# A change to a kernel

A Trainium2 kernel in raw Bass. Each change is traced through the code before it is run; then its result is given, and at the end why.

## The inputs

From the reference program:

~~~python
D_MODEL = 1024
BATCH = 1
SEQ = 512
DEPTH = 2
HEAD_DIM = 64
D_RNN = D_MODEL // 2
H_RNN = D_RNN // HEAD_DIM
RNN_BLOCK = D_RNN // H_RNN
CONV_W = 4
RG_C = 8.0
H_FOX = (D_MODEL // 2) // HEAD_DIM
FOX_W = H_FOX * HEAD_DIM
H_SB = D_MODEL // HEAD_DIM
SB_W = H_SB * HEAD_DIM
D_FF = 11 * D_MODEL // 4
Q_BLOCK = 128
RMS_EPS = 1e-6
N_EVEN = (DEPTH + 1) // 2
N_ODD = DEPTH // 2
HY_IN = 2 * D_RNN + 3 * FOX_W + H_FOX
HY_MIX = D_RNN + FOX_W
DEPTH_2 = 1
GRID_W = 64
CTX_LEN = 256
CHUNK = 128
RET_HEADS = 4
RET_DK = 128
RET_DV = 128
ML_HEADS = 4
ML_DH = 128
RET_W = RET_HEADS * RET_DK
RET_VW = RET_HEADS * RET_DV
ML_W = ML_HEADS * ML_DH
N_ML_GATES = 4 * ML_HEADS
FFN_HIDDEN = -((-8 * D_MODEL) // (3 * 256)) * 256
ROPE_BASE = 10000.0
EPS = 1e-6
IN_WIDTHS = (RET_W, RET_W, RET_VW, RET_VW, ML_W, ML_W, ML_W, ML_W, N_ML_GATES, D_MODEL, D_MODEL)
IN_COLS = sum(IN_WIDTHS)
_drawn_inputs = setup_inputs
def setup_inputs(seed=0):
    out = dict(first_inputs(seed))
    for name, value in second_inputs(seed + 1).items():
        if name != "x":
            out[name + "_2"] = value
    return out
def setup_inputs(seed=0):
    import zlib
    import numpy as np
    out = dict(_drawn_inputs(seed))
    spreads = {}
    factors = {'rg_gate_b': 8.0,
     'fox_qk_norm': 4.487,
     'b_ada_2': 2.796,
     'norm1_gain_2': 7.507,
     'norm2_gain_2': 8.0,
     'final_gain_2': 2.834}
    for name, (base, spread) in spreads.items():
        noise = np.random.default_rng([zlib.crc32(name.encode()), seed]).standard_normal(out[name].shape)
        drawn = base * np.exp(spread * noise) if base else spread * noise
        out[name] = __import__('jax').numpy.asarray(drawn.astype(out[name].dtype))
    for name, factor in factors.items():
        out[name] = (out[name] * factor).astype(out[name].dtype)
    return out
~~~

## The kernel

This version passes the check below. Parts that the changes do not touch are left out, as marked.

~~~python
from contextlib import ExitStack
import numpy as np
import concourse.bass as bass
from concourse import mybir
P = 128
D, S, SC = 1024, 512, 256
KT = D // P
FF = 2816
FT = FF // P
UNIT = 2048
UC = 256
FOXH, SBH, HD = 8, 16, 64
NH = 4
TB = S // P
# ... lines 15 to 19 left out
_n = 0
for _name, _k in (("ffn0", 8), ("ffn1", 8), ("ffn2", 8), ("ffn3", 8), ("mix0", 8), ("mix1", 8), ("norm1", 8),
                  ("norm2", 8), ("final", 8), ("b_ada", 48), ("conv_w", 16), ("conv_b", 4), ("gate_b", 8),
                  ("soft", 12), ("qk", 2), ("fox_b", 1), ("ml_b", 2), ("cond", 16)):
# ... lines 24 to 30 stand in the diff
U_FFN = [0, 49, 83, 133, 209]
U_HY, U_HYO, U_SB, U_SBO, U_B2, U_B2O = 34, 45, 117, 129, 167, 205
N_UNITS = 243
class Tally:
    def __init__(self, sem):
        self.sem, self.n = sem, 0
    def up(self, k=1):
        self.n += k
        return self.sem, k
    def now(self):
        return self.sem, self.n
# ... lines 42 to 58 left out
def build(nc, A):
    ctx = ExitStack()
    with ctx:
# ... lines 62 to 69 left out
        XT = sb("XT", [P, KT, S])
        HH, HL = sb("HH", [P, KT, S], F32R), sb("HL", [P, KT, S], F32R)
# ... lines 72 to 75 left out
        IDENT, ONES = sb("IDENT", [P, P]), sb("ONES", [P, P])
        EPSC = sb("EPSC", [P, 1])
        SQT, SSACC, RINV = sb("SQT", [P, 2, S]), sb("SSACC", [P, S]), sb("RINV", [P, S])
        HT = sb("HT", [P, 2, S])
        SPT = sb("SPT", [P, 8, 12])
        MOD = sb("MOD", [P, 48, 2])
        CSC = sb("CSC", [P, 3, KT])
        QKG = sb("QKG", [P, 2])
        RCOL = sb("RCOL", [P, TB])
        CS = sb("CS", [P, 16])
        LGS = sb("LGS", [P, 20])
        NGC, GCP, WS = sb("NGC", [P, 8]), sb("GCP", [P, 8]), sb("WS", [P, 8, 2])
        CEX, TE = sb("CEX", [P, 4]), sb("TE", [P, 4])
        SIL, G = HT, SQT
# ... lines 90 to 102 left out
        lead = [("RQ", [P, 4, S], F32), ("MQ", [P, 4, S], F32), ("RK", [P, 4, S], F32), ("RV", [P, TB, 512], F32),
                ("MK", [P, 4, S], F32), ("MV", [P, TB, 512], F32), ("CRK", [P, 2, 512], F32),
                ("CRV", [P, 2, 512], F32), ("CMK", [P, 2, 512], F32), ("CMV", [P, 2, 512], F32)]
        b2 = layout("b2", lead + [("CT", [P, KT, SC], F32), ("HCH", [P, KT, SC], F32R), ("HCL", [P, KT, SC], F32R),
                                  ("ROPE", [P, 2, S], F32), ("SW", [P, 2, S], F32)])
        gr = layout("gr", lead + [("IG", [P, S + SC], F32), ("FG", [P, S + SC], F32)])
        rw = layout("rw", lead + [("CT", [P, KT, SC], F32), ("REL", [P, 896], F32), ("MX", [P, 896], F32), ("POS", [P, S], F32),
                                  ("QF", [P, 2, S], F32), ("SM", [P, TB, S], F32), ("KS", [P, 4, P], F32), ("ST", [P, 2, P], F32)])
        mw = layout("mw", lead + [("MO", [P, 4, S], F32), ("F", [P, S + SC], F32), ("GM", [P, S + SC], F32),
                                  ("AB", [P, S + SC], F32), ("SEL", [P, 8, P], F32), ("GCOL", [P, 6, 36], F32), ("ONE", [P, S], F32),
                                  ("MSK", [P, 2, P], F32), ("KS", [P, 2, 2, P], F32), ("QW", [P, 2, S], F32)])
        ml = layout("ml", lead[:2] + [("W0", [P, TB, S], F32), ("C0", [P, 4, S], F32)] + lead[4:6] + [("W1", [P, TB, S], F32), ("RG", [P, 4, S], F32)])
        po = layout("po", [("MH", [P, KT, S], F32R), ("YH", [P, KT, S], F32R), ("YL", [P, KT, S], F32R), ("ML", [P, KT, S], F32R),
                           ("CT", [P, KT, SC], F32), ("BG", [P, 8, S], F32)])
        def col(name, i=0, n=1, rows=P):
            c = VCOLS[name][0] + i
            return VEC[0:rows, c:c + n]
        def gain_of(name, t):
            return VEC[:, :].rearrange("p (n o) -> p n o", o=1)[:, t + VCOLS[name][0], :]
        def f32(ap):
# ... lines 123 to 129 stand in the diff
            "qk_sq", "qk_ss", "qk_rms", "qk_norm", "f_abs", "f_ln", "c_ready", "c_hi", "c_lo", "fx_const", "sb_const", "sb_sl", "sb_half", "sb_half_out",
            "fx_s", "fx_max", "fx_exp", "fx_p", "fx_t", "fx_pt", "fx_o",
            "sb_z", "sb_ln", "sb_tri", "sb_exp", "sb_o",
            "csq", "css_acc", "css_sum", "crms", "cht", "chh", "ch_ready", "rope_sw", "rope_done",
# ... lines 134 to 138 left out
        T["cond_ready"] = Tally(sem("cond_ready"))
# ... lines 140 to 152 left out
        def LA(m):
            return SPT[:, 6, m:m + 1]
        def LAN(m):
            return SPT[:, 6, 4 + m:5 + m]
        def SQC(t):
            return SQT[:, t % 2, 0:SC]
# ... lines 159 to 173 left out
        def _(sp):
            def load(slot, unit):
                sp.dma_start(RAW[slot][:, :], A["weights"][unit]).then_inc(raw_loaded[slot], 16)
            sp.dma_start(XT[:, :, :], A["x"]).then_inc(*T["x_upd"].up(16))
            load(0, 0)
            load(1, 1)
            with sp.Fori(0, (N_UNITS - 2) // 2) as i:
                for s in range(2):
                    sp.wait_ge(T["w_lo"].sem, 2 * i + s + 1)
                    load(s, 2 * i + s + 2)
            sp.wait_ge(T["w_lo"].sem, N_UNITS - 2)
            load((N_UNITS - 1) % 2, N_UNITS - 1)
            sp.wait_ge(T["ht_ready"].sem, 8 * (N_NORM["final"] - N_LATE) + 8)
            sp.dma_start(A["out"], XT[:, :, :]).then_inc(*T["out_stored"].up(16))
            sp.wait_ge(*T["out_stored"].now())
        @block.gpsimd
        def _(pool):
            def const(dst, src):
                pool.dma_start(dst, src).then_inc(*T["const_in"].up(16))
# ... lines 193 to 198 stand in the diff
                    half(i + ADA_PER * f, 1)
                    pool.wait_ge(T["ada_step"].sem, 16 * i + (16 * ADA_PER * f + 16))
                    half(i + (ADA_PER * f + 1), 0)
                pool.wait_ge(T["ada_step"].sem, 16 * ADA_PER * (f + 1) - 8)
                half(ADA_PER * (f + 1) - 1, 1)
            conditioning(0)
            pool.wait_ge(T["ada_mod"].sem, ADA_PER)
            pool.wait_ge(T["visit_done"].sem, U_HY)
            pool.memset(hy["UP"][:, :, 0:4], 0.0).then_inc(*T["up_clear"].up())
            const(hy["BD"][:, :, :], A["c_gates"])
            const(hy["B64"][:, :], A["c_b64"])
            const(hy["PT"][:, 1, 2, 0:P], A["c_causal"])
# ... lines 211 to 216 stand in the diff
            pool.wait_ge(T["visit_done"].sem, U_B2)
            const(b2["CT"][:, :, :], A["ctx"])
            const(b2["ROPE"][:, :, :], A["c_rope"])
            pool.wait_ge(T["rope_done"].sem, 8)
            pool.wait_ge(T["visit_done"].sem, U_B2 + V_RET)
            const(rw["REL"][:, :], A["c_rel"])
            const(rw["POS"][:, :], A["c_pos"])
            pool.wait_ge(T["rt_out"].sem, 4)
            const(mw["SEL"][:, :, :], A["c_sel_ml"])
            const(mw["MSK"][:, :, :], A["c_msk_ml"])
        @block.scalar
        def _(act):
            st, sm = T["act_step"], T["small"]
# ... lines 230 to 233 left out
            def split(u):
                if u < N_UNITS:
                    act.wait_ge(raw_loaded[u % 2], 16 * (u // 2 + 1))
                    split_hi(u % 2, u - 1 if u >= 2 else None)
            def split_at(base, per, i, off):
# ... lines 239 to 241 left out
                split_hi(u % 2, free if not isinstance(free, int) or free > 0 else None)
            def logs_table():
                act.preload_act_table_set("natural_log_exp_and_others")
            def root_inverse(dst, src, width):
                act.activation(dst, src, ACT.Ln, scale=1.0 / width, bias=EPSC[:, 0:1]).then_inc(*st.up())
                act.wait_ge(*st.now())
                return act.activation(dst, dst, ACT.Exp, scale=-0.5)
            def inverse(m):
                logs_table()
                act.wait_ge(T["ss_sum"].sem, m + 1)
                root_inverse(RINV[:, :], PS[:, 4, :], D).then_inc(*T["rms_ready"].up())
            def high_x(name, t):
                act.activation(HH[:, t, :], XT[:, t, :], ACT.Copy, scale=gain_of(name, t)).then_inc(*T["hh_ready"].up())
            def norm(m, shift=None):
# ... lines 256 to 258 left out
                for kt in range(KT):
                    act.wait_ge(T["ht_ready"].sem, 8 * (m - N_LATE) + kt + 1)
                    if shift is None:
                        ins = act.activation(HH[:, kt, :], HT[:, kt % 2, :], ACT.Copy)
# ... lines 263 to 269 stand in the diff
                    norm(m_, shift)
                def high_g(i):
                    act.wait_ge(T["g_mul"].sem, 22 * n + 2 * i + 2)
                    for m in range(2):
                        last = act.activation(GH[:, 2 * i + m, :], G[:, m, :], ACT.Copy)
                    last.then_inc(*T["gh_ready"].up())
                def pair(i, first):
                    split_at(u0, 2, i, 1)
# ... lines 278 to 283 stand in the diff
                        act.wait_ge(T["visit_done"].sem, 2 * i + v0 + 1)
                    for m in range(2):
                        if late:
                            act.wait_ge(T["a_ready"].sem, 2 * i + (22 * n + m + 1))
                        act.activation(SIL[:, m, :], SIL[:, m, :] if late else PS[:, m, :], ACT.Silu).then_inc(*T["silu_ready"].up())
                pair(0, True)
                with act.Fori(1, FFN_IN // 2) as i:
                    pair(i, False)
                high_g(FFN_IN // 2 - 1)
                residual(RES[f"ffn{n}"], u0 + FFN_IN, 3, n < 4, ("mix0", "ffn2", "mix1", None, None)[n])
            def residual(r, u0, chunks, loop, then=None):
                def group(i, j):
                    for c in range(chunks):
                        if not (isinstance(i, int) and u0 + chunks * (2 * i + j) + c + 1 >= N_UNITS):
                            split_at(u0, 2 * chunks, i, chunks * j + c + 1)
                    act.wait_ge(T["ss_acc"].sem, 4 * i + (8 * (r + 1) + 2 * j))
                    act.wait_ge(T["x_upd"].sem, 4 * i + (X0 + 8 * r + 2 * j + 2))
                    for m in range(2 * (then is not None)):
                        high_x(then, 4 * i + (2 * j + m))
                    for m in range(2):
                        act.activation(SQT[:, m, :], XT[:, 4 * i + 2 * j + m, :], ACT.Square).then_inc(*T["sq_ready"].up())
                if loop:
                    with act.Fori(0, 2) as i:
# ... lines 307 to 312 left out
            def feat(dst, i, b, func=ACT.Copy, scale=1.0):
                for m in range(2):
                    last = act.activation(dst[:, 2 * i + m, :], PS[:, b + m, :], func, scale=scale)
                return last
            def tok(dst, i, b, blocks=TB, scale=1.0):
                for t in range(0, blocks, 2):
                    last = act.activation(dst[:, t:t + 2, UC * i:UC * i + UC],
# ... lines 320 to 342 stand in the diff
                for m in range(4):
                    act.wait_ge(T["rg_mm"].sem, 4 * g + m + 1)
                    act.activation(dst[:, m, :], PS[:, m, :], ACT.Sigmoid, bias=col("gate_b", 4 * g + m)).then_inc(*T["rg_sig"].up())
            def squares(t0):
                act.wait_ge(T["evac"].sem, 4 if t0 < 4 else 6)
                for t in (t0, t0 + 1):
# ... lines 349 to 351 left out
                    act.activation(SQT[:, t % 2, :], src, ACT.Square).then_inc(*T["qk_sq"].up())
            def roots(t0):
                logs_table()
                for t in (t0, t0 + 1):
# ... lines 356 to 360 left out
                    root_inverse(HT[:, t % 2, :], PS[:, t % 2, :], HD).then_inc(*T["qk_rms"].up())
# ... lines 362 to 372 left out
            act.wait_ge(*T["rg_sig"].now())
            act.wait_ge(T["xc_ready"].sem, 4)
            for m in range(4):
                act.activation(hy["UP"][:, m, 0:S], hy["R"][:, m, :], ACT.Exp, scale=LA(m)).then_inc(*st.up())
            act.wait_ge(*st.now())
            for m in range(4):
                act.activation(hy["R"][:, m, :], hy["R"][:, m, :], ACT.Tanh, scale=LAN(m)).then_inc(*T["rg_at"].up())
# ... lines 380 to 398 left out
            act.activation(fa, fa, ACT.Exp, scale=-1.0).then_inc(*st.up())
            act.wait_ge(*st.now())
            act.activation(fa, fa, ACT.Ln, bias=1.0).then_inc(*T["f_ln"].up())
            act.wait_ge(T["const_in"].sem, 16 * 4)
# ... lines 403 to 433 left out
            act.wait_ge(T["const_in"].sem, 16 * 7)
            for n, name in enumerate(("TRI", "NONE", "MASK")):
                act.activation(sbm[name][:, :], sbm["W"][:, 0, P * n:P * n + P], ACT.Copy)
            act.activation(sbm["EYE"][:, :], IDENT[:, :], ACT.Copy).then_inc(*T["sb_const"].up())
            def sb_logs(h):
# ... lines 439 to 443 left out
                act.wait_ge(*st.now())
                act.activation(E, E, ACT.Exp, scale=-1.0).then_inc(*st.up())
                act.wait_ge(*st.now())
                act.activation(E, E, ACT.Ln, bias=1.0).then_inc(*T["sb_ln"].up())
            def sb_weights(h):
                act.wait_ge(T["sb_tri"].sem, h + 1)
                if h == 0:
                    act.wait_ge(*T["sb_const"].now())
                if h >= 2:
                    act.wait_ge(T["sb_o"].sem, h - 1)
                act.activation(sbm["W"][:, h % 2, :], zs(h)[:, 0:1280], ACT.Exp).then_inc(*T["sb_exp"].up())
# ... lines 455 to 480 left out
            def take(k):
                (name, i), b = B2_VISITS[k][1], bank(k)
                act.wait_ge(T["visit_done"].sem, U_B2 + k + 1)
                if name in ("rq", "rk"):
                    scale = P ** -0.5 if name == "rk" else 1.0
# ... lines 486 to 504 left out
                else:
                    kind, scale = B2_VISITS[k][0], P ** -0.5 if name in ("crk", "mk", "cmk") else 1.0
# ... lines 507 to 512 left out
            for k in range(V_RET):
                if k == 2:
                    act.wait_ge(T["const_in"].sem, 16 * 9)
                    act.wait_ge(T["ss_acc"].sem, 8 * (N_NORM["norm1"] + 1))
                    for t in range(KT):
                        if t >= 2:
                            act.wait_ge(T["css_acc"].sem, t - 1)
                        act.activation(SQC(t), b2["CT"][:, t, :], ACT.Square).then_inc(*T["csq"].up())
# ... lines 521 to 532 left out
            for h in range(NH):
                act.wait_ge(T["rt_e"].sem, h + 1)
                act.activation(rw["MX"][:, :], rw["MX"][:, :], ACT.Exp).then_inc(*T["rt_x"].up())
                if h:
                    retained(h - 1)
                act.activation(rw["QF"][:, 0, :], rw["POS"][:, :], ACT.Exp, scale=LGS[:, h:h + 1]).then_inc(*T["rt_qx"].up())
                act.activation(rw["QF"][:, 1, :], rw["POS"][:, :], ACT.Exp, scale=LGS[:, 12 + h:13 + h],
                               bias=LGS[:, 16 + h:17 + h]).then_inc(*T["rt_qx"].up())
# ... lines 541 to 543 left out
                act.activation(TE[:, 2:4], CEX[:, 2:4], ACT.Exp, scale=LGS[:, 4 + h:5 + h]).then_inc(*T["rt_ce"].up())
# ... lines 545 to 550 left out
            act.activation(mw["AB"][0:36, :], mw["AB"][0:36, :], ACT.Exp, scale=-1.0).then_inc(*st.up())
            act.wait_ge(*st.now())
            act.activation(mw["AB"][0:36, :], mw["AB"][0:36, :], ACT.Ln, bias=1.0).then_inc(*T["ml_ln"].up())
# ... lines 554 to 558 left out
            act.activation(GCP[:, :], PS[:, 1, 0:8], ACT.Copy, scale=-1.0).then_inc(*T["ml_gc"].up())
            act.wait_ge(*T["ml_gc"].now())
            for k in range(2 * NH):
                r = 32 * (k % 2) + k // 2
                act.activation(WS[:, k, :], mw["GCOL"][:, 0:2, r], ACT.Exp, bias=NGC[:, k:k + 1]).then_inc(*T["ml_ws"].up())
# ... lines 564 to 570 left out
            for k in range(2 * NH):
# ... lines 572 to 584 left out
                act.activation(HT[:, d, :], PS[:, 3, :], ACT.Exp).then_inc(*T["ml_w"].up())
# ... lines 586 to 588 left out
            for t in range(0, 8, 2):
                srcs = [b2["RQ" if t < 4 else "MQ"][:, (t + m) % 4, :] for m in range(2)]
                for m in range(2):
# ... lines 592 to 594 left out
                    act.activation(SQT[:, m, :], srcs[m], ACT.Square).then_inc(*T["hn_sq"].up())
# ... lines 596 to 606 left out
            for i in range(2):
# ... lines 608 to 613 left out
                for m in range(4):
                    act.wait_ge(T["up_m"].sem, 4 * i + m + 1)
                    act.activation(po["MH"][:, 4 * i + m, :], SQT[:, m % 2, :], ACT.Copy).then_inc(*T["up_hi"].up())
# ... lines 617 to 619 left out
            ffn(4, lambda kt: MOD[:, 24 + kt, 0:1])
            norm(N_NORM["final"])
        @block.vector
        def _(dve):
            st, sm = T["dve_step"], T["small"]
# ... lines 625 to 627 left out
            def split(u):
                if u < N_UNITS:
                    split_lo(u % 2, u)
            def split_at(base, per, i, off):
                split_lo((base + off) % 2, per * i + (base + off))
            def step(ins):
                ins.then_inc(*st.up())
                dve.wait_ge(*st.now())
            def low_x(m, name, t):
                dve.wait_ge(T["hh_ready"].sem, t + (8 * m + 1))
                dve.scalar_tensor_tensor(HL[:, t, :], XT[:, t, :], gain_of(name, t), f32(HH[:, t, :]), ALU.mult, ALU.subtract)\
                    .then_inc(*T["h_ready"].up())
            def norm(m, gain, shift=None):
                dve.wait_ge(T["rms_ready"].sem, m + 1)
                final = m == N_NORM["final"]
                def scaled(kt):
                    dst = XT[:, kt, :] if final else HT[:, kt % 2, :]
                    if kt >= 2 and not final:
                        dve.wait_ge(T["h_ready"].sem, 8 * m + kt - 1)
                    dve.scalar_tensor_tensor(dst, XT[:, kt, :], gain(kt), RINV[:, :], ALU.mult, ALU.mult).then_inc(*T["ht_ready"].up())
                def low(kt):
                    dve.wait_ge(T["hh_ready"].sem, 8 * m + kt + 1)
                    if shift is None:
                        ins = dve.tensor_tensor(HL[:, kt, :], HT[:, kt % 2, :], f32(HH[:, kt, :]), ALU.subtract)
                    else:
                        ins = dve.scalar_tensor_tensor(HL[:, kt, :], HT[:, kt % 2, :], shift(kt), f32(HH[:, kt, :]), ALU.add, ALU.subtract)
                    ins.then_inc(*T["h_ready"].up())
                scaled(0)
                for kt in range(KT):
                    if kt + 1 < KT:
# ... lines 658 to 660 left out
            def sum_square(count, slot):
                dve.wait_ge(T["sq_ready"].sem, count + 1)
                dve.wait_ge(T["ss_acc"].sem, count)
                dve.tensor_tensor(SSACC[:, :], SSACC[:, :], SQT[:, slot, :], ALU.add).then_inc(*T["ss_acc"].up())
            def rms_columns():
                dve.wait_ge(T["rcol_mm"].sem, T["rcol_ready"].n + 1)
                dve.tensor_copy(RCOL[:, :], PS[:, 2 if T["rcol_ready"].n == 0 else 7, 0:TB]).then_inc(*T["rcol_ready"].up())
                dve.wait_ge(*T["rcol_ready"].now())
            def over_rms(dst, i, b, t0, blocks):
                for t in range(blocks):
# ... lines 671 to 684 stand in the diff
                            dve.wait_ge(T["ada_step"].sem, 16 * u + (2 * k + j - 1))
                            ins = dve.scalar_tensor_tensor(ACC[:, j, :], w, c, ACC[:, j, :], ALU.mult, ALU.add)
                        ins.then_inc(T["ada_step"].sem, 1)
            def modulation(i, base):
                dve.wait_ge(T["ada_mm"].sem, i + (base + 1))
# ... lines 690 to 696 stand in the diff
                    norm(m_, gain, shift)
                def scaled(i, first):
                    if first:
                        dve.wait_ge(T["rms_ready"].sem, m_ + 1)
                    if not first or n:
# ... lines 702 to 705 left out
                def gated(i):
                    if not isinstance(i, int) or 22 * n + 2 * i > 0:
# ... lines 708 to 716 left out
                    for m in range(2 * late):
                        dve.wait_ge(T["g_scaled"].sem, 2 * i + (22 * n + m + 1))
                        dve.tensor_tensor(G[:, m, :], G[:, m, :], SIL[:, m, :], ALU.mult).then_inc(*T["g_mul"].up())
# ... lines 720 to 746 stand in the diff
                cleared = st.n
                def group(i, j):
                    for c in range(chunks):
                        if not (isinstance(i, int) and u0 + chunks * (2 * i + j) + c + 1 >= N_UNITS):
                            split_at(u0, 2 * chunks, i, chunks * j + c + 1)
                    dve.wait_ge(T["visit_done"].sem, 2 * chunks * i + (u0 + chunks * (j + 1)))
                    for m in range(2):
                        t = 4 * i + 2 * j + m
                        dve.scalar_tensor_tensor(XT[:, t, :], PS[:, 4 + 2 * j + m, :], scale if isinstance(scale, float) else scale(t),
                                                 XT[:, t, :], ALU.mult, ALU.add).then_inc(*T["x_upd"].up())
# ... lines 757 to 759 left out
                    for m in range(2):
                        sum_square(4 * i + (8 * (r + 1) + 2 * j + m), m)
                if loop:
                    with dve.Fori(0, 2) as i:
                        group(i, 0)
                        group(i, 1)
                else:
                    for i in range(2):
                        group(i, 0)
# ... lines 769 to 803 stand in the diff
                split(U_HY + k + 1)
            def convolve(m):
                taps = [UP[:, m, 1 + j:1 + j + S] for j in range(4)]
                step(dve.tensor_scalar(XC[:, m, :], taps[0], col("conv_w", m), col("conv_b", m), ALU.mult, ALU.add))
                for j in range(1, 4):
                    ins = dve.scalar_tensor_tensor(XC[:, m, :], taps[j], col("conv_w", 4 * j + m), XC[:, m, :], ALU.mult, ALU.add)
# ... lines 810 to 812 left out
            def gain(m):
                dve.wait_ge(T["rg_at"].sem, m + 1)
                if m:
                    dve.wait_ge(*T["rg_b2"].now())
                step(dve.tensor_tensor(HT[:, 0, :], UP[:, m, 0:S], UP[:, m, 0:S], ALU.mult))
                dve.scalar_tensor_tensor(R[:, m, :], HT[:, 0, :], 1.0, R[:, m, :], ALU.add, ALU.mult).then_inc(*T["rg_b2"].up())
            def recur(m):
                dve.wait_ge(T["rg_sq"].sem, m + 1)
                step(dve.tensor_tensor(I[:, m, :], I[:, m, :], R[:, m, :], ALU.mult))
                step(dve.tensor_tensor_scan(XC[:, m, :], UP[:, m, 0:S], I[:, m, :], 0.0, ALU.mult, ALU.add))
                dve.tensor_tensor(XC[:, m, :], XC[:, m, :], hy["GT"][:, m, :], ALU.mult).then_inc(*T["y_f32"].up())
            def normed(t):
                dst = (hy["Q"] if t < 4 else hy["K"])[:, t % 4, :]
                dve.wait_ge(T["qk_rms"].sem, t + 1)
                dve.scalar_tensor_tensor(dst, dst, QKG[:, t // 4:t // 4 + 1], HT[:, t % 2, :], ALU.mult, ALU.mult).then_inc(*T["qk_norm"].up())
            def take(k):
# ... lines 829 to 832 left out
                elif name == "f":
                    last = dve.tensor_tensor(F0, PS[0:8, b, :], RINV[0:8, :], ALU.mult)
                else:
                    dst, o = (UP, 4) if name == "u" else (hy["GT" if name == "gate" else name.upper()], 0)
                    for m in range(2):
                        last = dve.tensor_tensor(dst[:, 2 * i + m, o:S + o], PS[:, b + m, :], RINV[:, :], ALU.mult)
# ... lines 839 to 887 left out
            step(dve.tensor_scalar(F0, F0, col("fox_b", rows=8), None, ALU.add))
# ... lines 889 to 897 left out
            dve.tensor_tensor_scan(C[0:8, :], F2, F0, 0.0, ALU.mult, ALU.add).then_inc(*T["c_ready"].up())
# ... lines 899 to 910 left out
            def fox_norm(h):
                dve.wait_ge(T["fx_exp"].sem, TB * (h + 1))
                sums = hy["ST"][:, h % 2, TB:2 * TB]
                step(dve.reciprocal(sums, sums))
# ... lines 915 to 920 left out
            for h in range(FOXH):
                fox_max(h)
                fox_norm(h)
                if h % 2:
# ... lines 925 to 930 stand in the diff
                ins = dve.scalar_tensor_tensor(CSC[:, k, :], MOD[:, lo:lo + 8, j], 1.0, col(g, 0, 8), ALU.add, ALU.mult)
                if k < 2:
# ... lines 933 to 939 stand in the diff
                    dve.wait_ge(T["visit_done"].sem, U_SB + k + 1)
                else:
                    dve.wait_ge(T["sb_half"].sem, k - 2)
                if name == "v":
                    last = over_rms(sbm["V"], i, 7 if b is None else b, 2 * s, 2)
                else:
                    last = dve.scalar_tensor_tensor(sbm[name.upper()][:, 2 * i + s, :], PS[:, 7 if b is None else b, :],
                                                    HD ** -0.5 if name == "q" else 1.0, RINV[:, :], ALU.mult, ALU.mult)
                if s:
                    last.then_inc(*T["evac"].up())
                elif b is None:
                    last.then_inc(*T["sb_half_out"].up())
            for k in range(3):
                split(U_SB + k + 1)
# ... lines 954 to 959 left out
            def sb_soft(h):
# ... lines 961 to 964 left out
                step(dve.scalar_tensor_tensor(E, zs(h)[:, 0:1280], 0.0, E, ALU.max, ALU.add))
# ... lines 966 to 970 left out
            for h in range(SBH):
                sb_soft(h)
                for k, s in sb_halves(h):
                    take_half(k, s)
                    if s == 0:
                        split(U_SB + k + 1)
# ... lines 977 to 980 left out
            ffn(3)
            norm(N_NORM["norm1"], lambda kt: CSC[:, 0, kt:kt + 1], lambda kt: MOD[:, kt, 0:1])
            def prepare(k):
                split(U_B2 + k + 1)
            prepare(0)
            for k in range(V_RET):
                if k == 2:
                    step(dve.memset(SSC, 0.0))
                    for t_ in range(KT):
                        dve.wait_ge(T["csq"].sem, t_ + 1)
                        dve.tensor_tensor(SSC, SSC, SQC(t_), ALU.add).then_inc(*T["css_acc"].up())
                        dve.wait_ge(*T["css_acc"].now())
                if k == 4:
                    dve.wait_ge(T["crms"].sem, 1)
                    for t_ in range(KT):
                        if t_ >= 2:
                            dve.wait_ge(T["ch_ready"].sem, t_ - 1)
                        dve.scalar_tensor_tensor(SQC(t_), b2["CT"][:, t_, :], CSC[:, 1, t_:t_ + 1], RINC, ALU.mult, ALU.mult).then_inc(*T["cht"].up())
                        dve.wait_ge(T["chh"].sem, t_ + 1)
# ... lines 1000 to 1002 left out
                if name in ("rq", "rk"):
                    dve.wait_ge(T["const_in"].sem, 16 * 9)
                    for m in range(2):
# ... lines 1006 to 1013 left out
                        dve.tensor_tensor(q, q, b2["SW"][:, 0, :], ALU.add).then_inc(*T["rope_done"].up())
                prepare(k + 1)
            dve.wait_ge(T["const_in"].sem, 16 * 11)
            dve.wait_ge(T["evac"].sem, ev(V_RET - 1))
            MX, SM, KS = rw["MX"], rw["SM"], rw["KS"]
            for h in range(NH):
# ... lines 1020 to 1022 left out
                dve.scalar_tensor_tensor(MX[:, :], rw["REL"][:, :], LGS[:, h:h + 1], MX[:, :], ALU.mult, ALU.min).then_inc(*T["rt_e"].up())
# ... lines 1024 to 1056 left out
            dve.tensor_tensor(F[0:36, :], F[0:36, :], GM[0:36, :], ALU.add).then_inc(*T["ml_rows"].up())
# ... lines 1058 to 1074 left out
            dve.wait_ge(T["const_in"].sem, 16 * 13)
            own_keys(0)
            own_keys(1)
            for h in range(NH):
                for d_ in range(2):
# ... lines 1080 to 1082 left out
                    dve.tensor_tensor(mw["QW"][:, d_, :], b2["MQ"][:, h, :], SQT[:, d_, :], ALU.mult).then_inc(*T["ml_qw"].up())
# ... lines 1084 to 1090 left out
                for d_ in range(2):
# ... lines 1092 to 1099 left out
                    else:
                        step(dve.tensor_tensor(den, PS[:, 4, :], den, ALU.mult))
                        dve.wait_ge(T["ml_h"].sem, k)
                        dve.tensor_tensor(b2["MQ"][:, h, :], SSACC[:, :], den, ALU.add).then_inc(*T["ml_h"].up())
# ... lines 1104 to 1106 left out
            for m in range(4):
                dve.wait_ge(*T["ml_h"].now())
                dve.tensor_tensor(b2["MQ"][:, m, :], b2["MQ"][:, m, :], mw["MO"][:, m, :], ALU.mult).then_inc(*T["hn_in"].up())
            for t_ in range(8):
                y = b2["RQ" if t_ < 4 else "MQ"][:, t_ % 4, :]
                dve.wait_ge(T["hn_rms"].sem, t_ + 1)
# ... lines 1113 to 1125 left out
            for i in range(2):
# ... lines 1127 to 1133 left out
                for m in range(4):
# ... lines 1135 to 1139 left out
                    dve.tensor_tensor(b, a, b, ALU.add).then_inc(*T["up_m"].up())
                    dve.wait_ge(*T["up_m"].now())
# ... lines 1142 to 1146 left out
            ffn(4, lambda kt: CSC[:, 2, kt:kt + 1], lambda kt: MOD[:, 24 + kt, 0:1], lambda t: MOD[:, 40 + t, 0:1])
            norm(N_NORM["final"], lambda kt: col("final", kt))
        @block.tensor
        def _(pe):
# ... lines 1151 to 1154 left out
            def tile(x, k, tokens):
                return x[k][:, 0:tokens] if isinstance(x, list) else x[:, k, 0:tokens]
            def feature_major(slot, xh, xl, banks, tokens=S, k0=0, n=KT, start=True, stop=True, width=UC, ready=None, m0=0):
# ... lines 1158 to 1166 left out
            def token_major(slot, xh, xl, b, blocks, t0=0):
                wh, wl = (w[slot][:, :].rearrange("p (k c) -> p k c", c=UC) for w in (WH, WL))
                for t in range(blocks):
                    out = PS[:, b + t // 2, UC * (t % 2):UC * (t % 2) + UC]
                    c = slice(P * (t0 + t), P * (t0 + t) + P)
                    for k in range(KT):
                        last = three(out, xh[:, k, c], xl[:, k, c], wh[:, k, :], wl[:, k, :], k == 0, k == KT - 1)
                return last
            def norm(m):
                pe.wait_ge(T["ss_acc"].sem, 8 * (m + 1))
                pe.matmul(PS[:, 4, :], ONES[:, :], SSACC[:, :], start=True, stop=True).then_inc(*T["ss_sum"].up())
            def rms_columns(b):
                for t in range(TB):
                    last = pe.matmul(PS[:, b, t:t + 1], RINV[:, P * t:P * t + P], IDENT[:, 0:1], start=True, stop=True)
                last.then_inc(*T["rcol_mm"].up())
            def ffn(n):
                m = N_NORM[FFN_NORM[n]]
                u0, late = U_FFN[n], m < N_LATE
                if not late:
                    norm(m)
                carries = n < N_ADA // ADA_PER
                def conditioning(i):
                    u = i + ADA_PER * n
                    pe.wait_ge(T["ada_step"].sem, 16 * i + (16 * ADA_PER * n + 16))
                    if not isinstance(i, int) or u > 0:
                        pe.wait_ge(T["ada_mod"].sem, u)
                    for m in range(2):
# ... lines 1194 to 1200 stand in the diff
                            pe.wait_ge(T["g_mul" if s else "a_ready" if late else "silu_ready"].sem, 2 * i + 22 * n)
                        feature_major((u0 + s) % 2, HH, HL, banks, ready=8 * m if first and s == 0 else None)\
# ... lines 1203 to 1215 stand in the diff
                    for c, n in enumerate(chunks):
                        u = u0 + len(chunks) * j + c
                        pe.wait_ge(T["w_lo"].sem, 2 * len(chunks) * i + (u + 1))
                        if g0 is not None:
                            pe.wait_ge(T["g_ready"].sem, g0 + sum(chunks[:c + 1]))
                        if c == 0:
                            pe.wait_ge(T["x_upd"].sem, 4 * i + (X0 + 8 * r + 2 * j - 2))
                        feature_major(u % 2, xh, xl, (4 + 2 * j, 5 + 2 * j), k0=sum(chunks[:c]), n=n, start=c == 0,
                                      stop=c == len(chunks) - 1).then_inc(*T["visit_done"].up())
                if loop:
                    with pe.Fori(0, 2) as i:
# ... lines 1227 to 1232 left out
            def project(u, kind, b, ready=None):
# ... lines 1234 to 1236 left out
                elif kind == "cgates":
                    last = feature_major(u % 2, b2["HCH"], b2["HCL"], (b, b + 1), tokens=SC)
                elif kind == "tok":
                    last = token_major(u % 2, HH, HL, b, TB)
# ... lines 1241 to 1247 stand in the diff
                    pe.wait_ge(T["evac"].sem, EV["hy"] + k - 1)
                project(U_HY + k, HY_VISITS[k][0], hy_bank(k), 8 * N_NORM["mix0"] if k == 0 else None)
            def gates(g):
                for m in range(4):
# ... lines 1252 to 1255 left out
            def head_sums(t0):
                for t in (t0, t0 + 1):
# ... lines 1258 to 1260 left out
                    pe.matmul(PS[:, t % 2, :], hy["B64"][:, :], SQT[:, t % 2, :], start=True, stop=True).then_inc(*T["qk_ss"].up())
# ... lines 1262 to 1267 left out
            pe.wait_ge(T["const_in"].sem, 16 * 4)
# ... lines 1269 to 1295 left out
            def values(out_bank, h, v, probs, widths):
                r = slice(64 * (h % 2), 64 * (h % 2) + 64)
                for j in range(TB):
                    last = pe.matmul(PS[r, out_bank, P * j:S], v[:, j, HD * h:HD * h + HD], probs(j), start=j == 0, stop=True,
# ... lines 1300 to 1399 left out
            for k in range(V_RET):
                if k == 4:
                    pe.wait_ge(T["css_acc"].sem, 8)
                    pe.wait_ge(T["evac"].sem, ev(2))
                    pe.matmul(PS[:, 4, 0:SC], ONES[:, :], SSC, start=True, stop=True).then_inc(*T["css_sum"].up())
# ... lines 1405 to 1443 left out
            pe.wait_ge(T["const_in"].sem, 16 * 13)
# ... lines 1445 to 1500 left out
            for p in range(4):
                visit(V_UP + p)
                for t in (2 * p, 2 * p + 1):
# ... lines 1504 to 1506 left out
                    pe.matmul(PS[:, t % 2, :], ONES[:, :], SQT[:, t % 2, :], start=True, stop=True).then_inc(*T["hn_ss"].up())
# ... lines 1508 to 1572 left out
def _pack(a):
# ... lines 1574 to 1576 left out
    ffn = [_ffn_units(g["ffn_w_in"][l, k], g["ffn_w_out"][l, k]) for l in range(2) for k in range(2)]
# ... lines 1578 to 1627 left out
def kernel(**inputs):
# ... lines 1629 to 1631 left out
    arrays, A = {}, {}
    for name, a in _pack(inputs).items():
        arrays["in_" + name] = a
        A[name] = nc.dram_tensor("in_" + name, a.shape, F32, kind="ExternalInput").ap()
    A["out"] = nc.dram_tensor("out_t", (P, KT, S), F32, kind="ExternalOutput").ap()
# ... lines 1637 to 1639 left out
~~~

## The check

Each version is built for the chip and then run in the instruction-level simulator with its race detector on. The run must end, and the outputs must be finite and agree with the reference within bounds. A version can fail by a data race, a semaphore race, a deadlock, NaN or inf, wrong values, a read of memory that it has not written, or a refusal by the build. The simulator fills memory that was never written with NaN and refuses most reads of bytes that still belong to an earlier tile. The race detector takes semaphore waits and drains, with what follows from them, as order. Queue order serves between TensorE's matmuls and transposes, except in the row-tile case below; on another engine it does not order a compute instruction's write after an earlier compute instruction's read, whatever the distance. It also counts as data races, when nothing orders them, two engines on one PSUM bank and 32-partition quadrant, reads included; two matmuls from different row tiles of one tiling mode into one bank and quadrant; and two Pool instructions in which different Q7 cores both read or both write the same 16 partitions, the cores being counted from each operand's start partition. A wait on an engine's compute instruction covers its earlier compute instructions. Most reads of SBUF or PSUM bytes last written under another tensor's name are refused, padding included.

## Change 1, to the kernel above

~~~diff
--- before.py
+++ after.py
@@ -24,7 +24,7 @@
     VCOLS[_name] = (_n, _k)
     _n += _k
 NVEC = _n
-N_ADA, ADA_PER = 24, 12
+N_ADA, ADA_PER = 24, 8
 FFN_IN, FFN_OUT = 22, 12
 FFN_UNITS = FFN_IN + FFN_OUT
 FFN_CHUNKS = (8, 8, 6)
@@ -123,7 +123,7 @@
             return ap.bitcast(F32)
         raw_loaded = [sem(f"raw_loaded{s}") for s in range(2)]
         T = {n: Tally(sem(n)) for n in (
-            "vec_in", "x_upd", "const_in", "ada_in", "ada_step", "ada_mm", "ada_mod", "mod_ready", "small", "act_step", "dve_step", "pool_step",
+            "vec_in", "small_in", "x_upd", "const_in", "ada_in", "ada_step", "ada_mm", "ada_mod", "mod_ready", "small", "act_step", "dve_step", "pool_step",
             "w_hi", "w_lo", "visit_done", "evac", "sq_ready", "ss_acc", "ss_sum", "rms_ready", "ht_ready", "hh_ready",
             "h_ready", "rcol_mm", "rcol_ready", "a_ready", "silu_ready", "g_scaled", "g_mul", "gelu_ready", "gh_ready", "g_ready", "out_stored",
             "xc_ready", "rg_mm", "rg_sig", "rg_at", "rg_b2", "rg_sq", "y_f32", "y_hi", "y_ready", "up_clear",
@@ -193,6 +193,8 @@
             def conditioning(f):
                 def half(u, h):
                     pool.dma_start(ADAW[:, :], A["w_ada"][u, :, 1024 * h:1024 * h + 1024]).then_inc(*T["ada_in"].up(16))
+                if f:
+                    pool.wait_ge(T["ada_step"].sem, 16 * ADA_PER * f)
                 half(ADA_PER * f, 0)
                 with pool.Fori(0, ADA_PER - 1) as i:
                     pool.wait_ge(T["ada_step"].sem, 16 * i + (16 * ADA_PER * f + 8))
@@ -211,6 +213,8 @@
             const(hy["PT"][:, 1, 0:2, :], A["c_sel_fox"])
             pool.wait_ge(T["visit_done"].sem, U_FFN[1])
             conditioning(1)
+            conditioning(2)
+            pool.wait_ge(T["ada_mod"].sem, N_ADA)
             pool.wait_ge(T["visit_done"].sem, U_SB)
             for n, (name, src) in enumerate((("TRI", "c_tri"), ("NONE", "c_negones"), ("MASK", "c_strict"))):
                 const(sbm["W"][:, 0, P * n:P * n + P], A[src])
@@ -263,7 +267,7 @@
                     else:
                         ins = act.activation(HH[:, kt, :], HT[:, kt % 2, :], ACT.Identity, bias=shift(kt))
                     ins.then_inc(*T["hh_ready"].up())
-            def ffn(n, shift=None):
+            def ffn(n, shift=None, lead=None):
                 u0, v0, m_ = U_FFN[n], U_FFN[n], N_NORM[FFN_NORM[n]]
                 late = m_ < N_LATE
                 if not late:
@@ -278,6 +282,8 @@
                     if not first:
                         high_g(i - 1)
                     elif late:
+                        if lead:
+                            lead()
                         inverse(m_)
                     split_at(u0, 2, i, 2)
                     if not late:
@@ -320,23 +326,27 @@
                                           PS[:, b + t // 2, :].rearrange("p (t c) -> p t c", t=2), ACT.Copy, scale=scale)
                 return last
             act.dma_start(VEC[:, :], A["vec"]).then_inc(*T["vec_in"].up(16))
-            act.dma_start(IDENT[:, :], A["c_ident"]).then_inc(*T["vec_in"].up(16))
-            act.dma_start(ONES[:, :], A["c_ones"]).then_inc(*T["vec_in"].up(16))
-            act.dma_start(CEX[:, :], A["c_cex"]).then_inc(*T["vec_in"].up(16))
-            act.wait_ge(*T["vec_in"].now())
+            for dst, name in ((IDENT, "c_ident"), (ONES, "c_ones"), (CEX, "c_cex")):
+                act.dma_start(dst[:, :], A[name]).then_inc(*T["small_in"].up(16))
+            act.wait_ge(T["vec_in"].sem, 16)
             act.activation(CS[:, :], col("cond", 0, 16), ACT.Silu).then_inc(*T["cond_ready"].up())
-            act.wait_ge(sm.sem, 1)
-            act.activation(SPT[:, 1, :], SPT[:, 0, :], ACT.Exp, scale=-1.0).then_inc(*sm.up())
-            act.wait_ge(sm.sem, 3)
-            act.activation(SPT[:, 3, :], SPT[:, 2, :], ACT.Ln).then_inc(*sm.up())
             act.wait_ge(T["x_upd"].sem, X0)
             for t in range(KT):
-                if t >= 2:
-                    act.wait_ge(T["ss_acc"].sem, t - 1)
                 high_x("ffn0", t)
-                act.activation(SQT[:, t % 2, :], XT[:, t, :], ACT.Square).then_inc(*T["sq_ready"].up())
-            split(0)
-            ffn(0)
+                if t == 1:
+                    split(0)
+            def start_sums():
+                for t in range(KT):
+                    if t >= 2:
+                        act.wait_ge(T["ss_acc"].sem, t - 1)
+                    act.activation(SQT[:, t % 2, :], XT[:, t, :], ACT.Square).then_inc(*T["sq_ready"].up())
+                act.wait_ge(*T["small_in"].now())
+                logs_table()
+                act.wait_ge(sm.sem, 1)
+                act.activation(SPT[:, 1, :], SPT[:, 0, :], ACT.Exp, scale=-1.0).then_inc(*sm.up())
+                act.wait_ge(sm.sem, 3)
+                act.activation(SPT[:, 3, :], SPT[:, 2, :], ACT.Ln).then_inc(*sm.up())
+            ffn(0, lead=start_sums)
             def prepare(k):
                 split(U_HY + k + 1)
             def gate(g, dst):
@@ -671,14 +681,13 @@
                     last = dve.tensor_scalar(dst[:, t0 + t, UC * i:UC * i + UC], PS[:, b + t // 2, UC * (t % 2):UC * (t % 2) + UC],
                                              RCOL[:, t0 + t:t0 + t + 1], None, ALU.mult)
                 return last
-            def conditioning(u, first=False):
-                for k in range(KT):
-                    if k % 4 == 0:
-                        dve.wait_ge(T["ada_in"].sem, 32 * u + 4 * k + 16)
+            def conditioning(u, h):
+                dve.wait_ge(T["ada_in"].sem, 32 * u + 16 * h + 16)
+                for k in range(4 * h, 4 * h + 4):
                     for j in range(2):
                         w, c = ADAW[:, UC * (k % 4):UC * (k % 4) + UC], CS[:, 2 * k + j:2 * k + j + 1]
                         if k == 0:
-                            if not first:
+                            if not isinstance(u, int) or u > 0:
                                 dve.wait_ge(T["ada_mm"].sem, u)
                             ins = dve.tensor_scalar(ACC[:, j, :], w, c, None, ALU.mult)
                         else:
@@ -690,7 +699,7 @@
                 for m in range(2):
                     ins = dve.tensor_copy(MOD[:, 2 * i + (2 * base + m), :], PS[:, 7, 2 * m:2 * m + 2])
                 ins.then_inc(T["ada_mod"].sem, 1)
-            def ffn(n, gain=None, shift=None, scale=0.5):
+            def ffn(n, gain=None, shift=None, scale=0.5, lead=None):
                 u0, m_ = U_FFN[n], N_NORM[FFN_NORM[n]]
                 late = m_ < N_LATE
                 if not late:
@@ -720,27 +729,30 @@
                     dve.wait_ge(T["gh_ready"].sem, i + 11 * n + 1)
                     for m in range(2):
                         dve.tensor_tensor(GL[:, 2 * i + m, :], G[:, m, :], f32(GH[:, 2 * i + m, :]), ALU.subtract).then_inc(*T["g_ready"].up())
-                def pair(i, first):
+                def pair(i, first, carry):
                     split_at(u0, 2, i, 1)
                     if not first:
                         gated(i - 1)
+                    elif lead:
+                        lead()
+                    if carry:
+                        if not first:
+                            modulation(i - 1, ADA_PER * n)
+                        conditioning(i + ADA_PER * n, 0)
                     split_at(u0, 2, i, 2)
                     if late:
                         scaled(i, first)
-                    if n < N_ADA // ADA_PER:
-                        if first:
-                            conditioning(ADA_PER * n, n == 0)
-                            modulation(0, ADA_PER * n)
-                            conditioning(ADA_PER * n + 1)
-                        else:
-                            modulation(i, ADA_PER * n)
-                            conditioning(i + (ADA_PER * n + 1))
-                pair(0, True)
-                with dve.Fori(1, FFN_IN // 2) as i:
-                    pair(i, False)
+                    if carry:
+                        conditioning(i + ADA_PER * n, 1)
+                carries = n < N_ADA // ADA_PER
+                pair(0, True, carries)
+                with dve.Fori(1, ADA_PER) as i:
+                    pair(i, False, carries)
+                if carries:
+                    modulation(ADA_PER - 1, ADA_PER * n)
+                with dve.Fori(ADA_PER, FFN_IN // 2) as i:
+                    pair(i, False, False)
                 gated(FFN_IN // 2 - 1)
-                if n < N_ADA // ADA_PER:
-                    modulation(ADA_PER - 1, ADA_PER * n)
                 residual(RES[f"ffn{n}"], u0 + FFN_IN, 3, n < 4, scale, ("mix0", "ffn2", "mix1", None, None)[n])
             def residual(r, u0, chunks, loop, scale, then=None):
                 dve.memset(SSACC[:, :], 0.0).then_inc(*st.up())
@@ -769,35 +781,39 @@
                         group(i, 1)
             step(dve.memset(EPSC[:, :], EPS))
             step(dve.memset(SSACC[:, :], 0.0))
-            dve.wait_ge(T["vec_in"].sem, 64)
-            dve.wait_ge(T["cond_ready"].sem, 1)
+            dve.wait_ge(T["vec_in"].sem, 16)
             Z = col("soft", 0, 12)
             a, e, u, l, d, t, la, sp = (SPT[:, k, :] for k in range(8))
             dve.scalar_tensor_tensor(a, Z, -1.0, Z, ALU.mult, ALU.max).then_inc(*sm.up())
-            dve.wait_ge(sm.sem, 2)
-            sm.n = 2
-            dve.tensor_scalar(u, e, 1.0, None, ALU.add).then_inc(*sm.up())
-            dve.wait_ge(sm.sem, 4)
-            step(dve.tensor_scalar(d, u, -1.0, 1e-7, ALU.add, ALU.max))
-            step(dve.reciprocal(d, d))
-            step(dve.tensor_tensor(l, l, e, ALU.mult))
-            step(dve.tensor_tensor(l, l, d, ALU.mult))
-            step(dve.scalar_tensor_tensor(t, u, 1.0, e, ALU.is_equal, ALU.mult))
-            step(dve.tensor_tensor(l, l, t, ALU.add))
-            step(dve.tensor_scalar(t, Z, -1.0, 0.0, ALU.mult, ALU.max))
-            step(dve.tensor_tensor(sp, t, l, ALU.add))
-            step(dve.tensor_scalar(SPT[:, 6, 0:4], SPT[:, 7, 0:4], -8.0, None, ALU.mult))
-            step(dve.tensor_scalar(SPT[:, 6, 4:8], SPT[:, 7, 0:4], 8.0, None, ALU.mult))
-            step(dve.tensor_scalar(LGS[:, 0:8], SPT[:, 7, 4:12], -1.0, None, ALU.mult))
-            step(dve.tensor_copy(LGS[:, 8:16], SPT[:, 7, 4:12]))
-            step(dve.tensor_scalar(LGS[:, 16:20], SPT[:, 7, 8:12], -(S + 1.0), None, ALU.mult))
-            step(dve.tensor_scalar(QKG[:, 0:1], col("qk", 0), HD ** -0.5, None, ALU.mult))
-            step(dve.tensor_copy(QKG[:, 1:2], col("qk", 1)))
             for t_ in range(KT):
                 low_x(N_NORM["ffn0"], "ffn0", t_)
-                sum_square(t_, t_ % 2)
-            split(0)
-            ffn(0)
+                if t_ == 1:
+                    split(0)
+            def start_sums():
+                for t_ in range(KT):
+                    sum_square(t_, t_ % 2)
+                dve.wait_ge(T["small_in"].sem, 48)
+                dve.wait_ge(T["cond_ready"].sem, 1)
+                dve.wait_ge(sm.sem, 2)
+                sm.n = 2
+                dve.tensor_scalar(u, e, 1.0, None, ALU.add).then_inc(*sm.up())
+                dve.wait_ge(sm.sem, 4)
+                step(dve.tensor_scalar(d, u, -1.0, 1e-7, ALU.add, ALU.max))
+                step(dve.reciprocal(d, d))
+                step(dve.tensor_tensor(l, l, e, ALU.mult))
+                step(dve.tensor_tensor(l, l, d, ALU.mult))
+                step(dve.scalar_tensor_tensor(t, u, 1.0, e, ALU.is_equal, ALU.mult))
+                step(dve.tensor_tensor(l, l, t, ALU.add))
+                step(dve.tensor_scalar(t, Z, -1.0, 0.0, ALU.mult, ALU.max))
+                step(dve.tensor_tensor(sp, t, l, ALU.add))
+                step(dve.tensor_scalar(SPT[:, 6, 0:4], SPT[:, 7, 0:4], -8.0, None, ALU.mult))
+                step(dve.tensor_scalar(SPT[:, 6, 4:8], SPT[:, 7, 0:4], 8.0, None, ALU.mult))
+                step(dve.tensor_scalar(LGS[:, 0:8], SPT[:, 7, 4:12], -1.0, None, ALU.mult))
+                step(dve.tensor_copy(LGS[:, 8:16], SPT[:, 7, 4:12]))
+                step(dve.tensor_scalar(LGS[:, 16:20], SPT[:, 7, 8:12], -(S + 1.0), None, ALU.mult))
+                step(dve.tensor_scalar(QKG[:, 0:1], col("qk", 0), HD ** -0.5, None, ALU.mult))
+                step(dve.tensor_copy(QKG[:, 1:2], col("qk", 1)))
+            ffn(0, lead=start_sums)
             XC, R, I, UP = hy["XC"], hy["R"], hy["I"], hy["UP"]
             F1, F2, F0, C = hy["PT"][0:8, 0, 0, :], hy["PT"][0:8, 0, 1, :], hy["PT"][0:8, 0, 2, :], hy["PT"][:, 0, 3, :]
             def prepare(k):
@@ -925,6 +941,8 @@
                     out_low(5 + h // 2, HY_YH[4 + h // 2], HY_YL[4 + h // 2], PS[:, 6 + h // 2 % 2, :])
             residual(RES["hy"], U_HYO, 1, True, 1.0, "ffn1")
             ffn(1)
+            ffn(2)
+            dve.wait_ge(T["ada_mod"].sem, N_ADA)
             for j in range(2):
                 step(dve.tensor_tensor(MOD[:, :, j], MOD[:, :, j], col("b_ada", 0, 48), ALU.add))
             for k, (g, lo, j) in enumerate((("norm1", 8, 0), ("norm1", 8, 1), ("norm2", 32, 0))):
@@ -933,7 +951,6 @@
                     step(ins)
             ins.then_inc(*T["mod_ready"].up())
             dve.wait_ge(*T["mod_ready"].now())
-            ffn(2)
             def take_half(k, s, b=None):
                 name, i = SB_VISITS[k][1]
                 if s or b is not None:
@@ -1194,7 +1211,7 @@
                         for j in range(2):
                             last = pe.matmul(PS[:, 7, 2 * m + j:2 * m + j + 1], ACC[:, j, P * m:P * m + P], ONES[:, 0:1], start=True, stop=True)
                     last.then_inc(T["ada_mm"].sem, 1)
-                def pair(i, first):
+                def pair(i, first, carry):
                     for s, banks in ((0, (0, 1)), (1, (2, 3))):
                         pe.wait_ge(T["w_lo"].sem, 2 * i + (u0 + s + 1))
                         if not first:
@@ -1203,13 +1220,13 @@
                             .then_inc(*T["visit_done"].up())
                         if late and first and s == 0:
                             norm(m)
-                        if carries and (s == 1 if first else s == 0):
-                            conditioning(i)
-                pair(0, True)
-                with pe.Fori(1, FFN_IN // 2) as i:
-                    pair(i, False)
-                if carries:
-                    conditioning(ADA_PER - 1)
+                    if carry:
+                        conditioning(i)
+                pair(0, True, carries)
+                with pe.Fori(1, ADA_PER) as i:
+                    pair(i, False, carries)
+                with pe.Fori(ADA_PER, FFN_IN // 2) as i:
+                    pair(i, False, False)
                 residual(RES[f"ffn{n}"], u0 + FFN_IN, FFN_CHUNKS, GH, GL, n < 4, 22 * n)
             def residual(r, u0, chunks, xh, xl, loop, g0=None):
                 def group(i, j):
@@ -1241,7 +1258,7 @@
                 else:
                     last = token_major(u % 2, b2["HCH"], b2["HCL"], b, 2)
                 last.then_inc(*T["visit_done"].up())
-            pe.wait_ge(*T["vec_in"].now())
+            pe.wait_ge(*T["small_in"].now())
             ffn(0)
             def visit(k):
                 if k >= 4:
~~~

### Trace

1. Hunks in order.
 - `ADA_PER` 12→8, so conditioning spans three FFNs.
 - New semaphore `small_in`.
 - Pool `conditioning(f)`: an `ada_step` wait for f>0; `conditioning(2)` and an `ada_mod` wait of 24 before `U_SB`.
 - ACT `ffn`/`pair`: `lead` argument, called before `inverse`.
 - ACT start: IDENT, ONES and CEX move to `small_in`; squares and the SPT Exp/Ln move into `start_sums`; `split(0)` follows `high_x` of t=1.
 - DVE `conditioning(u, h)` in halves (ADAW, ACC, CS).
 - DVE `ffn`: `lead`, `carry`, two loops (1..7 and 8..10), modulation of pair i-1 (PSUM bank 7, MOD).
 - DVE start: `low_x` first; sums and SPT/LGS/QKG work in `start_sums`.
 - DVE: `ffn(2)` before the `b_ada` add, which waits for `ada_mod` 24.
 - PE: conditioning after both visits of a pair, split loops, and a `small_in` wait.

2. Semaphore totals at the start. ACT issues one DMA on `vec_in` (16) and three on `small_in` (48). ACT and DVE wait `vec_in` 16; ACT's `small_in.now()`, DVE's literal and PE's `now()` are all 48, since the ACT body is built before PE's. Every wait is for the full sum of its semaphore, so no partial DMA count can satisfy it. DVE's early reads are VEC only (`Z`, `gain_of`). ACT's early reads are VEC, XT (`x_upd` X0) and, in the splits, RAW (after `raw_loaded`). PE reads IDENT and ONES only after 48. Closed.

3. Does the start deadlock? ACT: `high_x` 0 and 1, `split(0)`, `high_x` 2..7, then in `pair(0, True)` split of unit 1, then `lead()`. DVE: `low_x` 0 and 1, `split(0)`, `low_x` 2..7, split of unit 1, then `lead()`. Each DVE step needs an ACT step that came earlier in ACT's list. In the leads, ACT square t≥2 waits `ss_acc` t-1 and DVE add t waits `sq_ready` t+1, so they alternate. After that `sm` runs 1 (DVE `a`, already done), 2 (ACT Exp), 3 (DVE `u`), 4 (ACT Ln), one chain with one possible increment per wait. DVE's `cond_ready` comes from ACT's Silu before all this. No cycle.

4. Is RINV's chain met? PE visits unit 0 after `h_ready` 8 and `w_lo` 1, then `norm(m)` waits `ss_acc` 8 and writes bank 4. ACT's `inverse` waits `ss_sum`, then raises `rms_ready`; DVE's `scaled(0, True)` waits that. DVE's `conditioning(0, 0)` comes before, needing `ada_in` 16 from the Pool's first DMA, which waits for nothing. EPSC was set by a DVE step before the `ss_acc` adds, so ACT's read is ordered through PE.

5. `G = SQT` and `SIL = HT`: can DVE overwrite SQT while the adds read it? DVE's first write to G follows `scaled(0, True)`, whose `rms_ready` wait follows ACT after PE after `ss_acc` 8. The last add is covered. ACT's squares are covered by `sq_ready`.

6. Conditioning counts, n=0. Each (k, j) raises `ada_step` by one, 8 per half, 16 per unit.
 - u=0: DVE waits `ada_in` 16, reaches `ada_step` 8; Pool at 8 issues half 1; DVE waits `ada_in` 32, reaches 16; Pool at 16 issues `half(1, 0)`; PE waits 16 and raises `ada_mm` to 1.
 - Pair i=4: DVE `modulation(3)` waits `ada_mm` 4, raises `ada_mod` to 4; `conditioning(4, 0)` waits `ada_mm` 4 before overwriting ACC, then `ada_in` 144. Half 1 waits 160. PE waits `ada_step` 80 and `ada_mod` 4.
 - i=7: PE waits 128; DVE's `modulation(7, 0)` after the loop waits `ada_mm` 8.
 Within ACC, k=4, j=0 waits `ada_step` 16u+7, the increment of k=3, j=0. Matches.

7. Can PE in `conditioning(i)` block DVE in the same pair? DVE pair i needs `visit_done` for gating i-1 and for `scaled(i)`. PE reaches pair i's visits after `conditioning(i-1)`, which needs `ada_step` 16i and `ada_mod` i-1, both raised in DVE's pair i-1. Both visits of pair i precede `conditioning(i)`, so DVE gets banks 0..3 first. PE's s=1 needs `g_mul` 2i, raised by `gated(i-1)` ahead of `modulation(i-1)`. `split_at(..., 1)` precedes it, giving `w_lo` 2i+2. No cycle.

8. FFN boundaries. n=1: Pool finishes `half(7, 1)` after `ada_step` 120; `half(8, 0)` waits 128, then also `visit_done` 49. DVE at u=8 waits `ada_mm` 8 and PE waits `ada_mod` 8, both met in ffn(0). n=2: `half(16, 0)` waits 256, so ADAW's last readers have finished, and at most one half is in flight on `ada_in`. It may land during pairs 8..10 or the residual of ffn(1). Does any other work use ADAW's bytes there? 49+34=83, so ffn(2) follows directly and the printed residual touches XT, PSUM, SQT, SSACC, HH, HL, VEC, GH, GL and, for the weights, RAW, WH and WL. ADAW's placement is left out; nothing printed conflicts.

9. Bank 7: conditioning against residual. `modulation(7)` precedes `gated(10)` on DVE. PE's residual group j=0 must pass its third chunk, `g_ready` g0+22, before j=1 writes bank 7, and that wait covers the earlier modulation read. In the other direction, ffn(1)'s residual reads of bank 7 precede DVE's `ada_step` increments of ffn(2), which PE awaits before writing bank 7. Ordered both ways.

10. Is MOD complete? Indices run 2·(0..23)+m = 0..47. DVE waits `ada_mod` 24, then adds `b_ada`; the wait covers its own writes. Every printed MOD use (CSC, norm1, ffn(4)) follows. Is `mod_ready` awaited by another engine before ffn(2)? Such a line would hang, but no printed line does so, and the places are left out.

11. Reuse of the arena for `sbm`: Pool waits `ada_mod` 24 and `visit_done` 117 (83+34) before its constants. ACC's last PE read is before `ada_mm` 24, which DVE has awaited. The next ADAW overwrite is therefore ordered. For `hy`, the Pool's `ada_mod` wait is now 8, the correct count for ffn(0).

12. Loop split for non-carrying FFNs: trips 1..7 and 8..10 make 10, as before. The Tally `up` inside a second traced loop changes only build-time counts; the printed waits on `a_ready`, `g_mul`, `g_ready` and `visit_done` use formulas. `st` is used outside these loops in the printed lines, so `cleared = st.n` stays true. The closure names `Z, e, u, l, d, t, sp` are bound before `ffn(0)` calls `start_sums` and not rebound between.

13. Later readers of moved writes: `LA(m)` is read by ACT after `xc_ready` 4 from DVE, later than the lead; LGS and QKG likewise follow on DVE. Operands keep their engines, shapes and memories; no buffer grows.

14. Weighing: no fault was met. The riskiest access is `half(16, 0)` overwriting ADAW early, closed by `pool.wait_ge(T["ada_step"].sem, 16 * ADA_PER * f)`. The residual doubt is a left-out `mod_ready` wait or ADAW's placement. The forecast is a pass.

Verdict before the run: it passes the check (chance of passing: 86 in 100).

### Result

The version passed the check.

## Why change 1 passed

A near version failed with a data race:

~~~text
RaceCondition: Single-core race (core 0)
WRITE(ff_ADAW) without proper synchronization with prior op WRITE(ff_ADAW) that updates ada_in to 512, but this WRITE only waited on ada_in >= 496. Both are SDMA packets (numbered per (queue, engine) ring, over the whole run, in the order their producers registered them): prior is packets on SWDGE queue 0 (qPoolDynamic) engines 0,1,2,3,4,5,6,7,8,9,10,11,12,13,14,15 (#35 on engine 0); current is packets on SWDGE queue 0 (qPoolDynamic) engines 0,1,2,3,4,5,6,7,8,9,10,11,12,13,14,15 (#36 on engine 0): same ring (engine 0), but no packet from #35 up to (not including) #36 carries DMB or WB, and a b [cut]
[cut]
~~~

From that version to this one:

~~~diff
--- before.py
+++ after.py
@@ -194,4 +194,6 @@
                 def half(u, h):
                     pool.dma_start(ADAW[:, :], A["w_ada"][u, :, 1024 * h:1024 * h + 1024]).then_inc(*T["ada_in"].up(16))
+                if f:
+                    pool.wait_ge(T["ada_step"].sem, 16 * ADA_PER * f)
                 half(ADA_PER * f, 0)
                 with pool.Fori(0, ADA_PER - 1) as i:
~~~

The weak place is the seam between `conditioning(1)` and `conditioning(2)` on the Pool. The last half of the first call, `half(ADA_PER * (f + 1) - 1, 1)` with unit 15, raises `ada_in` to 512. `conditioning(2)` follows with no other wait and issues `half(16, 0)` into the same `ADAW`.

The line that holds it is `pool.wait_ge(T["ada_step"].sem, 16 * ADA_PER * f)`, which is 256 for f=2. DVE reaches 256 only after `conditioning(u, 1)` of unit 15, which waits `ada_in` 32·15+32 = 512. The earlier DMA has then landed, and all of its reads have completed.

The near version differs only by that line. Its last Pool wait was `ada_step` 248 (`16 * ADA_PER * (f + 1) - 8`), which implies only `ada_in` 32·15+16 = 496. That is the message's pair: 512 updated, 496 waited on.

The rule comes from the message, and the Trainium skill's DMA page agrees: the writes of two DMAs on one queue are not ordered by the queue, and only the full completion count shows that data has landed.

At f=1 the Pool's `ada_mod` wait for `ADA_PER` and `visit_done` wait for `U_FFN[1]` already stand before the call, so that seam was guarded without the new line.

On a chip. No chip run of this version is shown, and a pass in the simulator leaves that open.

The trace in hindsight. The forecast was right. Step 8 decided it: `half(16, 0)` waits 256, so the last readers of `ADAW` have finished; step 14 names the same line.

Step 8, "waits 128, then also `visit_done` 49", is reversed: the Pool waits `visit_done` 49 first, then 128 inside the call. Step 6, "waits `ada_mm` 4 before overwriting ACC, then `ada_in` 144", is reversed too: `conditioning(u, h)` opens with its `ada_in` wait, and the `ada_mm` wait follows at k=0. Step 2, "DVE's early reads are VEC only", is false: `low_x` also reads `XT` and `HH`, after its `hh_ready` wait. None of these changes the forecast.

Step 13, "LGS and QKG likewise follow on DVE", is false for LGS: ACT also reads it (`scale=LGS[:, h:h + 1]`), after `rt_e`, which DVE raises later than the lead.

Steps 7 and 12 rest partly on left-out lines (`scaled`, `gated`), and steps 8 and 10 left `ADAW`'s placement and a possible `mod_ready` wait open. The pass settles both doubts for the simulator.

To carry over. When two calls that each refill one DMA buffer are placed back to back, check that the first refill of the later call waits for the consumer count that implies the last DMA of the earlier call, not the one before it.
